# A change to a kernel

A Trainium2 kernel in raw Bass. Each change is traced through the code before it is run; then its result is given, and at the end why.

## The inputs

From the reference program:

~~~python
D_MODEL = 1024
BATCH = 1
SEQ = 512
DEPTH = 1
HEAD_DIM = 128
N_HEADS = D_MODEL // HEAD_DIM
GDN_HEADS = N_HEADS // 2
NSA_HEADS = N_HEADS - GDN_HEADS
GDN_WIDTH = GDN_HEADS * HEAD_DIM
NSA_WIDTH = NSA_HEADS * HEAD_DIM
GDN_CONV = 4
GDN_CHUNK = 64
CMP_BLOCK = 32
CMP_STRIDE = 16
SEL_BLOCK = 64
N_SELECT = 16
WINDOW = 512
Q_BLOCK = 128
D_FF = 2816
FFN_CONV = 3
N_GATES = 3
IN_SPLITS = (GDN_WIDTH, GDN_WIDTH, GDN_WIDTH, GDN_WIDTH, GDN_HEADS, GDN_HEADS,
             NSA_WIDTH, HEAD_DIM, HEAD_DIM, HEAD_DIM, HEAD_DIM, HEAD_DIM, HEAD_DIM,
             N_GATES * NSA_HEADS)
N_IN = 4 * GDN_WIDTH + 2 * GDN_HEADS + NSA_WIDTH + 6 * HEAD_DIM + N_GATES * NSA_HEADS
EPS = 1e-6
NEG_INF = -1e30
FORCE_BONUS = 1e4
CHUNK = 64
N_META = 16
META_PAD = (CHUNK - N_META % CHUNK) % CHUNK
RMS_EPS = 1e-6
GLA_HEADS = 4
GLA_DK = D_MODEL // 8
GLA_DV = D_MODEL // 4
GLA_GATE_RANK = 16
GLA_GATE_NORM = 16.0
GLA_QK = GLA_HEADS * GLA_DK
GLA_VW = GLA_HEADS * GLA_DV
def setup_inputs(seed=0):
    out = dict(first_inputs(seed))
    for name, value in second_inputs(seed + 1).items():
        if name != "x":
            out[name + "_2"] = value
    return out
def setup_inputs(seed=0):
    import zlib
    import numpy as np
    out = dict(_drawn_inputs(seed))
    spreads = {}
    factors = {'norm1_w': 4.274,
     'gdn_out_norm_w': 5.154,
     'nsa_q_norm_w': 8.0,
     'nsa_k_norm_cmp': 29.367,
     'nsa_k_norm_slc': 8.0,
     'nsa_k_norm_win': 8.0,
     'cmp_k_pos': 8.0,
     'cmp_v_pos': 61.259,
     'norm2_w': 3.692,
     'ffn_conv_b': 3.82,
     'gla_b_gate_2': 2.83,
     'gla_norm_w_2': 98.561,
     'ssd_d_2': 200.0,
     'ssd_norm_w_2': 182.304,
     'ln_final_w_2': 22.825,
     'ln_mix_w_2': 3.583,
     'ssd_conv_b_2': 32.753,
     'ln_ffn_w_2': 64.0}
    for name, (base, spread) in spreads.items():
        noise = np.random.default_rng([zlib.crc32(name.encode()), seed]).standard_normal(out[name].shape)
        drawn = base * np.exp(spread * noise) if base else spread * noise
        out[name] = __import__('jax').numpy.asarray(drawn.astype(out[name].dtype))
    for name, factor in factors.items():
        out[name] = (out[name] * factor).astype(out[name].dtype)
    return out
~~~

## The kernel

This version passes the check below. Parts that the changes do not touch are left out, as marked.

~~~python
import concourse.bass as bass
from concourse import mybir
from contextlib import ExitStack
F32 = mybir.dt.float32
R32 = mybir.dt.float32r
U32 = mybir.dt.uint32
B16 = mybir.dt.bfloat16
ALU = mybir.AluOpType
ACT = mybir.ActivationFunctionType
AX = mybir.AxisListType
M, A_, S_ = ALU.mult, ALU.add, ALU.subtract
NEG = -1e30
# ... lines 13 to 19 left out
    def wait_ge(self, mark, v):
        v += mark.base
        if v > self.met.get(mark.sem.name, 0):
            self.e.wait_ge(mark.sem, v)
            self.met[mark.sem.name] = v
    def then_inc(self, ins, mark):
        ins.then_inc(mark.sem, 1)
        self.sent[mark.name] = self.sent.get(mark.name, 0) + 1
        self.end = (mark, self.sent[mark.name])
    def settle(self):
        self.wait_ge(*self.end)
CHAINS = [
    [("ada_w", 2), ("w1", 24), ("at_s", 48), ("kV_mm", 3), ("ff", 68), ("qk_mm", 12), ("glo_mm", 2), ("vt_mm", 16),
     ("gk_t", 4), ("up_mm", 8), ("dt_mm", 1), ("x_mm", 48), ("gb_mm", 8), ("usk", 12), ("us", 8), ("w2", 8),
     ("wq_mm", 16), ("u_t", 128), ("v_mm", 63), ("vd", 8)],
# ... lines 35 to 46 left out
    [("cvs", 12), ("dc_a", 4), ("at_ex", 48), ("c_o", 4), ("fs", 22), ("qk_a", 4), ("vt", 16), ("ga", 16), ("pj_x",
     48), ("gbs", 8), ("mh", 8), ("stg", 96)],
    [("hid", 2), ("me_a", 2), ("g0_sc", 5), ("go_sq", 4), ("fhi", 22), ("gln", 2), ("ge", 8), ("oh", 8), ("dt_x",
     3), ("pj_z", 32)],
    [("me_sq", 1), ("u_sq", 15), ("at_pt", 48), ("go_rt", 4), ("ge_x", 4), ("cv2s", 24)],
    [("u_sr", 5), ("g1_sc", 5), ("go_hi", 4), ("gk_x", 4), ("pj_t", 16)],
    [("w1a", 10), ("g0_ex", 1), ("g2_sc", 5), ("go_c", 8), ("pj_tM", 4)],
# ... lines 54 to 61 stand in the diff
    [("ve_end", 9), ("ijw", 3)],
    [("w1v", 2), ("blk", 2), ("u_rc", 5), ("at_mx", 48), ("state", 3), ("go_lo", 4), ("fg", 22), ("gcum", 1),
     ("gkn", 4), ("ol", 8), ("cv2", 24), ("ml", 8), ("ab", 96)],
    [("cv", 12), ("tm", 5), ("at_p", 48), ("c_vn", 3), ("flo", 22), ("ge_d", 4), ("dt_av", 1), ("xe", 32)],
    [("u_fin", 15), ("at_lo", 16), ("go_m", 4), ("rd", 16), ("gk_d", 4), ("ss", 32)],
    [("me_v", 2), ("kc", 2), ("me_h", 1), ("g0_dv", 21), ("ge_n", 4), ("pj_cb", 4)],
    [("dc_v", 3), ("g1_dv", 21), ("gk_c", 4), ("xd", 32)],
# ... lines 69 to 99 left out
def together(*gens):
    for _ in weave(*gens):
# ... lines 102 to 115 left out
def bc(ap, n):
    a = ap.unsqueeze(2)
    return a.to_broadcast([a.shape[0], a.shape[1], n])
def rep(ap, n):
    a = ap.unsqueeze(1)
    return a.to_broadcast([a.shape[0], n, a.shape[2]])
def flat(ap):
    return ap.rearrange("p a b -> p (a b)")
# ... lines 124 to 129 left out
def const_array():
# ... lines 131 to 152 left out
    for name, a in parts:
        CONST[name] = (off, a.shape[1])
        off += a.shape[1]
    return np.concatenate([a.astype(np.float32) for _, a in parts], axis=1)
# ... lines 157 to 214 left out
def _build(nc, D, ctx):
    s = Sems(nc, ctx)
    def sb(name, shape, dt=F32, c=ctx):
        return c.enter_context(nc.sbuf_tensor(name, shape, dt))
    cst = sb("cst", [128, D["consts"].shape[1]])
    C = {k: cst[:, o:o + n] for k, (o, n) in CONST.items()}
    cols = sb("cols", [128, D["cols"].shape[1]])
# ... lines 222 to 240 left out
    bank = [ctx.enter_context(nc.psum_tensor(f"bank{i}", [128, 512], F32)) for i in range(8)]
# ... lines 242 to 251 left out
    def norm_bufs(i, c):
        return ([sb(f"nt{j}_{i}", [128, 512], F32, c) for j in range(2)],
                [sb(f"nq{j}_{i}", [128, 512], F32, c) for j in range(3)],
# ... lines 255 to 260 left out
    with ExitStack() as ar:
# ... lines 262 to 282 left out
        with ExitStack() as a2:
# ... lines 284 to 287 left out
            PC = sb("PC", [32, 128], F32, a2)
# ... lines 289 to 305 left out
    with ExitStack() as ar:
        oT = sb("oT", [128, 8, 512], F32, ar)
        qk = sb("qk", [128, 8, 512], F32, ar)
        with ExitStack() as am:
# ... lines 310 to 312 left out
            G = sb("G", [128, 4, 512], F32, am)
            kdt = sb("kdt", [128, 2, 512], F32, am)
            msk = sb("msk", [128, 1024], U32, am)
            vm = sb("vm", [16, 1024], F32, am)
# ... lines 317 to 327 left out
    lt, ltm = flat(oT[:, 0:4, :]), oT[:, 4, 0:64]
    g2w = oT[0:16, 5, :]
    glo = flat(oT[:, 6:8, :])[0:16, 0:528]
# ... lines 331 to 371 left out
    dtx, al2, xsm = xd[:, 0:160], flat(sg[:, :, :])[:, 0:256], flat(dg[:, :, :])[0:16, :]
    with ExitStack() as ar:
        sb("choice_lists", [128, 7040], F32, ar)
        pqT = sb("pqT", [128, 16, 512], F32, ar)
        sall = sb("sall", [128, 4, 16, 128], F32, ar)
    IN_SALL = {0: 0, 1: 1, 2: 3, 3: 2}
    gsel = sb("gsel", [128, 2, 128], U32)
    with ExitStack() as ar:
        s_ = sb("s_", [128, 16, 128], F32, ar)
        sr = sb("sr", [128, 128], F32, ar)
        top = sb("top", [128, 16, 16], F32, ar)
        tix = sb("tix", [128, 16, 16], U32, ar)
        tops = [top, cols[:, 0:256].rearrange("p (n k) -> p n k", n=16), top, top]
        tixs = [tix, cst[:, 256:512].bitcast(U32).rearrange("p (n k) -> p n k", n=16), tix, tix]
        Ah = [sb(f"Ah{j}", [128, 4, 128], F32, ar) for j in range(2)]
        Bh = [sb(f"Bh{j}", [128, 4, 128], F32, ar) for j in range(2)]
        ub = [sb(f"ub{j}", [128, 1024], F32, ar) for j in range(2)]
        stage = [sb(f"stage{j}", [128, 128, 64], F32, ar) for j in range(2)]
        gst = [sb(f"gst{j}", [128, ND], F32, ar) for j in range(2)]
    past = CONST["notfirst"][0]
    sel = cst[:, past:past + 384].rearrange("p (c k) -> p c k", c=3)
    red8 = cst[:, past + 384:past + 400].rearrange("p (c k) -> p c k", c=2)
    dot = flat(mT[:, :, :])
    by_h8 = lambda ap: ap.rearrange("p (h k) -> p h k", h=8)
# ... lines 396 to 402 stand in the diff
    eq = flat(s_[:, 0:8, :]).bitcast(B16).rearrange("p (a n) -> p a n", a=16)
    place = cst[:, CONST["lvl0"][0]:CONST["lvl0"][0] + 1024].bitcast(B16).rearrange("p (a n) -> p a n", a=16)
    with ExitStack() as ar:
        gv = [sb(f"gv{j}", [128, 2, ND], F32, ar) for j in range(3)]
        wv = [sb(f"wv{j}", [128, 6, 2, 64], F32, ar) for j in range(3)]
        sb("past_choice", [128, 128], F32, ar)
        sb("ub_kept", [128, 2048], F32, ar)
        ph = [sb(f"ph{j}", [128, 2, ND], R32, ar) for j in range(2)]
        pl = [sb(f"pl{j}", [128, 2, ND], R32, ar) for j in range(2)]
        with ExitStack() as a2:
            ub += [sb(f"ub{j}", [128, 1024], F32, a2) for j in range(2, 6)]
        ub += [flat(s_[:, 8 * j:8 * j + 8, :]) for j in range(2)]
# ... lines 415 to 417 left out
        fin = sb("fin", [128, 8, 512], F32, ar)
# ... lines 419 to 421 left out
    SLOT = {(n, i): k for k, (n, i, _, _) in enumerate(plan)}
# ... lines 423 to 439 left out
    def high(a, q):
# ... lines 441 to 445 left out
        a.then_inc(a.e.activation(wh[q % 2][:, 0:n], ring[k % 4][:, 0:n], ACT.Copy), s("whi"))
# ... lines 447 to 471 left out
    def end_sc(a):
        a.then_inc(a.e.activation(dots[:, 0:1], C["ones"][:, 0:1], ACT.Copy), s("sc_end"))
# ... lines 474 to 478 left out
    def mm(p, out, pairs, start=True, stop=True, check=True):
        for i, (l, r) in enumerate(pairs):
            ins = p.e.matmul(out, l, r, start=start and i == 0, stop=stop and i == len(pairs) - 1,
                             skip_group_check=not check)
        return ins
    def mm3(p, out, pairs, start=True, stop=True, check=True):
        each = []
        for (ah, al), (bh, bl) in pairs:
            each += [(ah, bh), (ah, bl), (al, bh)]
        return mm(p, out, each, start, stop, check)
    def tr(p, out, in_):
        k = in_.shape[0]
# ... lines 491 to 524 left out
    def run(g):
        for _ in g:
# ... lines 527 to 532 left out
    def on_all_rows(p, out, r):
        for j in range(4):
            ins = p.e.matmul(out[:, 128 * j:128 * j + 128], r[:, j:j + 1].to_broadcast([128, 128]), ident, start=j == 0,
# ... lines 536 to 589 left out
    def norm_high(a, i, shift=None):
        nt, nq, nr = nb[i]
        for k in range(8):
            a.wait_ge(s("nq"), 8 * i + k + 1)
            if shift is None:
                ins = a.e.activation(hh[:, k, 16:528], nq[k % 3][:, :], ACT.Copy)
# ... lines 596 to 604 left out
    def norm_ve(v, i, src, wcol, shift=None, out=None):
# ... lines 606 to 615 left out
        for k in range(8):
            if out is not None:
                v.then_inc(stt(v.e, out[:, k, :], src[:, k, :], wcol[:, k:k + 1], bank[6][:, :], M, M), s("fin"))
# ... lines 619 to 630 left out
    def ada_ve(v, i, k0, k1):
# ... lines 632 to 636 left out
        for k in range(k0, k1):
# ... lines 638 to 642 left out
            v.then_inc(ins, s("ada_sum") if k == 7 else s("ve"))
        gone("ada", i, s("ada_sum"), ada_at[i])
    def ada_pe(p, i):
        p.wait_ge(s("ada_sum"), ada_at[i])
# ... lines 647 to 708 left out
    def units_pe(p, x):
# ... lines 710 to 712 left out
        for j in range(lo, hi):
            T, c = unit[j][0].shape[1], 4 * (j - lo)
# ... lines 715 to 720 left out
    def units_all(p, x):
        lo, hi = UNITS[x]
        p.wait_ge(s("u_sr"), x + 1)
        for j in range(lo, hi):
            T, c = unit[j][0].shape[1], 4 * (j - lo)
# ... lines 726 to 729 left out
            else:
                ins = p.e.matmul(bank[4 + j % 3][:, 0:T], ur[0:T, c:c + 1].to_broadcast([T, 128]), ident[0:T, 0:T],
                                 start=True, stop=True)
            p.then_inc(ins, s("u_all"))
    def units_square(a, x):
        for j in range(*UNITS[x]):
# ... lines 736 to 738 left out
            a.then_inc(a.e.activation(rs[j % 4][:, 0:src.shape[1]], src, ACT.Square), s("u_sq"))
    def units_at(x):
        lo, hi = UNITS[x]
        T = unit[lo][0].shape[1]
        return (slice(0, 128), slice(0, 4 * (hi - lo)), unit[lo][1]) if T == 512 else (slice(0, T), slice(0, 1), unit[lo][1])
    def units_root(a, x):
        r, c, _ = units_at(x)
# ... lines 746 to 755 left out
    def units_scale(v, x):
        for j in range(*UNITS[x]):
            src, _, fac = unit[j]
            v.wait_ge(s("u_all"), j + 1)
            v.then_inc(stt(v.e, src, src, fac, bank[4 + j % 3][:, 0:src.shape[1]], M, M), s("u_fin"))
# ... lines 761 to 785 left out
        v.then_inc(v.e.tensor_tensor(blk[:, 0:16, :], src[:, :, 0:31], bc(pos[:, 0:16], 31), A_), s("ve"))
# ... lines 787 to 791 left out
    def decay_pe(p):
        g16 = flat(sm["g"][:, :, :])
# ... lines 794 to 815 left out
    def decay_ve(v):
# ... lines 817 to 828 left out
        v.then_inc(v.e.tensor_copy(flat(sm["gc"][:, :, :]), bank[3][:, 0:16]), s("ve"))
        v.then_inc(v.e.tensor_copy(flat(sm["gt"][:, :, :]), bank[3][:, 16:32]), s("ve"))
# ... lines 831 to 845 left out
    def meta_high(a):
        a.wait_ge(s("me_v"), 2)
        a.then_inc(a.e.activation(hh[:, :, 0:16], q16[:, :, :], ACT.Copy), s("me_a"))
# ... lines 849 to 862 left out
    def win1_pe(p):
        for n in dense(p, "win1", 0, 24, 2, 8, hk, h_ready(0), lambda n: bank[n % 3][:, :],
# ... lines 865 to 878 left out
            for x, at in enumerate((8, 12, 17, 19, 22)):
                if n == at:
# ... lines 881 to 883 left out
                if n == at + 2:
# ... lines 885 to 901 left out
    def win1_sc(a):
# ... lines 903 to 928 left out
        for n in range(14, 24):
            a.wait_ge(s("w1"), n + 1)
            if n < 16:
                ins = a.e.activation(kk2[:, n - 14, :], bank[n % 3][:, :], ACT.Copy)
            elif n < 20:
                ins = a.e.activation(nsq[:, n - 16, :], bank[n % 3][:, :], ACT.Copy)
# ... lines 935 to 1053 left out
    def lane_pe(p, j):
        t = chunk(j)
        for _ in range(j):
            yield
        for i, what in enumerate(LANE):
# ... lines 1059 to 1064 left out
            elif what == "g":
                ins = four(p, ps, lambda h: [(sm["g"][:, j, h:h + 1].to_broadcast([128, 128]), C["upper"])])
            elif what == "beta":
                ins = four(p, ps, lambda h: [(sm["beta"][:, j, h:h + 1].to_broadcast([128, 128]), ident)])
# ... lines 1069 to 1086 left out
    def lane_sc(a, j):
        t, sc = chunk(j), s(f"g{j}_sc")
        ps = quad(bank[j][:, :])
        def by_head(out, by, last):
            for h in range(4):
                ins = a.e.activation(out[:, h, :], ps[:, h, :], ACT.Copy, scale=sm[by][:, j, h:h + 1])
            a.then_inc(ins, sc if last else s("sc"))
        for _ in range(j):
            yield
        for i, what in enumerate(LANE):
# ... lines 1097 to 1110 left out
            elif what == "X0":
                a.then_inc(a.e.activation(t["X"], ps, ACT.Copy), sc)
            elif what == "w":
                a.then_inc(a.e.activation(t["wT"][:, :, :], ps, ACT.Copy), sc)
            else:
                a.then_inc(a.e.activation(t["u"][:, :, :], ps, ACT.Copy), sc)
    def lane_ve(v, j):
        t, dv = chunk(j), s(f"g{j}_dv")
        ps = quad(bank[j][:, :])
        tt = v.e.tensor_tensor
        AT, XT, Y, X = t["AT"][:, :, :], t["XT"][:, :, :], t["Y"][:, :, :], t["X"]
        for _ in range(j):
# ... lines 1123 to 1154 left out
    CHAIN_AT = {x: n for n, x in enumerate(CHAIN) if x}
    def chain_pe(p):
        lanes_read(p)
        for at in CHAIN:
            yield
            if at is None:
                continue
            what, mt = at
# ... lines 1163 to 1178 left out
            elif what == "norm":
# ... lines 1180 to 1182 left out
                p.then_inc(column_sums(p, bank[3], flat(t["XT"][:, :, :]), True), s("go_mm"))
# ... lines 1184 to 1188 left out
    def chain_high(a, x):
# ... lines 1190 to 1195 left out
        ins = a.e.activation(wh[q % 2][:, c], ring[k % 4][:, c], ACT.Copy)
# ... lines 1197 to 1205 left out
    def chain_sc(a):
        for n in range(len(CHAIN)):
# ... lines 1208 to 1210 left out
            for mt in range(4):
                t, at = chunk(mt), CHAIN_AT["norm", mt]
                if n == CHAIN_AT["out", mt]:
                    a.wait_ge(s("co_mm"), mt + 1)
                    a.then_inc(a.e.activation(t["out"], quad(bank[2][:, :]), ACT.Copy), s("c_o"))
                    a.settle()
                    a.then_inc(a.e.activation(t["XT"][:, :, :], t["out"], ACT.Square), s("go_sq"))
                if n == at + 1:
                    a.wait_ge(s("go_rc"), mt + 1)
                    a.then_inc(a.e.activation(gor[:, mt, :], gor[:, mt, :], ACT.Sqrt), s("go_rt"))
                if n == CHAIN_AT["all", mt] + 1:
                    a.wait_ge(s("go_m"), mt + 1)
                    a.then_inc(a.e.activation(hh[:, 0:4, 16 + 128 * mt:144 + 128 * mt], t["out"], ACT.Copy), s("go_hi"))
    def chain_ve(v):
        tt = v.e.tensor_tensor
        for n, step in enumerate(CHAIN):
# ... lines 1227 to 1229 left out
            for mt in range(4):
                t, at = chunk(mt), CHAIN_AT["norm", mt]
# ... lines 1232 to 1246 left out
                if n == at:
# ... lines 1248 to 1251 left out
                    v.then_inc(v.e.reciprocal(r, r), s("go_rc"))
# ... lines 1253 to 1278 left out
    def attn_pe(p):
        for n in range(51):
# ... lines 1281 to 1305 left out
            if n >= 5 and n % 3 == 2:
# ... lines 1307 to 1314 left out
                pairs = [(vcmp[0:31, :], PC[0:31, 0:128])]
                pairs += [(tm[:, j, 128 * b:128 * b + 128], PT[b][:, 128 * j:128 * j + 128])
                          for b in range(2) for j in range(mt + 1)]
                p.then_inc(mm(p, pm[:, 128:256], pairs, check=False), s("at_pv"))
# ... lines 1319 to 1323 left out
    def attn_sc(a):
        for n in range(51):
# ... lines 1326 to 1332 left out
            if 2 <= n < 50:
# ... lines 1334 to 1338 left out
                if br == 0:
                    ins = a.e.activation(PC[0:31, 0:128], bank[6][0:31, 0:128], ACT.Copy)
                else:
                    ins = a.e.activation(PT[br - 1][:, 0:L], bank[6][:, 0:L], ACT.Copy)
                a.then_inc(ins, s("at_pt"))
            if n >= 5 and n % 3 == 2:
# ... lines 1345 to 1347 left out
                a.then_inc(a.e.activation(hh[:, 4 + h, 16 + 128 * mt:144 + 128 * mt], pm[:, 128:256], ACT.Copy), s("at_hi"))
# ... lines 1349 to 1359 left out
                v.then_inc(v.e.tensor_reduce(s4[:, 0:1], ps[:, 0:span_of(n)], AX.X, ALU.max), s("ve"))
# ... lines 1361 to 1404 left out
    def ff_read(z):
        if z < 8:
            return s("r1"), z + 1
        half, n = divmod(z - 8, 30)
        return (s("fc"), 22 * half + n + 1) if n < 22 else (s("rd"), 8 * half + n - 21)
# ... lines 1410 to 1435 left out
    def ffn_sc(a):
        arrive(a, 3)
        r1 = lambda k: (s("r1"), k + 1)
        for i in range(3):
            next_high(a, "wout1", i)
            for k in (2 * i, 2 * i + 1):
                norm_square(a, 1, x1, k, r1)
# ... lines 1443 to 1449 left out
        for half in range(2):
            for n in range(22):
                t = 22 * half + n
                if n % 2 == 0:
                    a.wait_ge(s("fc"), t + 1)
                    a.then_inc(a.e.activation(fcv[t % 6][:, :], fcv[t % 6][:, :], ACT.Silu), s("fs"))
                else:
# ... lines 1457 to 1459 left out
                    a.then_inc(a.e.activation(ffh[:, n // 2, :], fcv[t % 6][:, :], ACT.Copy), s("fhi"))
# ... lines 1461 to 1478 left out
    def ffn_ve(v):
        arrive(v, 3)
        v.wait_ge(s("x1"), 16)
        for n in range(8):
            res_ve(v, n, n, 16, s("r1"))
# ... lines 1484 to 1489 left out
        for half in range(2):
            for n in range(22):
# ... lines 1492 to 1500 left out
                v.then_inc(stt(v.e, c[:, 2:512], ps[:, 0:510], w[:, 0:1], c[:, 2:512], M, A_), s("fc"))
# ... lines 1502 to 1518 left out
    def gla_in_pe(p):
        p.wait_ge(s("me_h"), 1)
        for i in range(4):
            w = tiles(take(p, "qk2", i), 2, 8)
            for y in range(2):
# ... lines 1524 to 1533 left out
                elif n >= 4:
                    for x in range(2):
                        m = 2 * n - 8 + x
                        if m >= 4:
                            p.wait_ge(s("qk_v"), m - 3)
# ... lines 1539 to 1541 left out
        for x in range(2):
            p.wait_ge(s("qk_v"), 5 + x)
            p.then_inc(mm3(p, bank[4 + x][:, 0:264], [(w(0, k), hk2(k, x)) for k in range(8)]), s("glo_mm"))
        gone("glow", 0, s("glo_mm"), 2)
        def decays():
            p.wait_ge(s("g2w"), 16)
            for h in range(4):
                p.wait_ge(*((s("glo"), 2) if h < 2 else (s("G"), h - 1)))
                p.then_inc(mm(p, bank[4 + h % 2][:, :], [(g2w[:, 128 * h:128 * h + 128], glo[:, 16:528])]), s("G_mm"))
            for h in range(4):
                ins = mm(p, bank[7][:, 256 + 16 * h:272 + 16 * h], [(g2w[:, 128 * h:128 * h + 128], glo[:, 0:16])],
                         check=False)
            p.then_inc(ins, s("G_mm"))
        for i in range(4):
# ... lines 1556 to 1563 left out
            if i == 0:
                p.wait_ge(s("qk_v"), 8)
                decays()
            elif i == 1:
                p.wait_ge(s("G"), 5)
            else:
                p.wait_ge(s("vm"), i - 1)
            p.then_inc(mm3(p, bank[6 + i % 2][:, 0:256], [(mk(k), w(k)) for k in range(8)]), s("vm_mm"))
            gone("v2", i, s("vm_mm"), i + 1)
    def gla_in_sc(a):
        arrive(a, 4)
        for n in range(4):
            a.wait_ge(s("qk_mm"), n + 1)
            a.then_inc(a.e.activation(qk[:, n, :], bank[n % 4][:, :], ACT.Copy, scale=128 ** -0.5), s("qk_a"))
# ... lines 1578 to 1583 left out
        for i in range(4):
            for j in range(4):
                a.wait_ge(s("vt_mm"), 4 * i + j + 1)
                a.then_inc(a.e.activation(vt[:, j, 256 * i:256 * i + 256], bank[j][:, 0:256], ACT.Copy), s("vt"))
# ... lines 1588 to 1596 left out
    def gla_in_ve(v):
# ... lines 1598 to 1600 left out
        for m in range(8):
            n, ps = 4 + m // 2, bank[4 + m % 4]
            v.wait_ge(s("qk_mm"), 5 + m)
            if m % 2 == 0:
                v.then_inc(v.e.tensor_copy(km[:, n - 4, :], ps[:, 0:16]), s("ve"))
                v.then_inc(v.e.tensor_copy(qk[:, n, 0:248], ps[:, 16:264]), s("qk_v"))
            else:
                v.then_inc(v.e.tensor_copy(qk[:, n, 248:512], ps[:, 0:264]), s("qk_v"))
            if m % 4 == 3:
                next_low(v, "qk2", n // 2)
        for x in range(2):
            v.wait_ge(s("glo_mm"), x + 1)
            v.wait_ge(s("xsp"), 16)
            v.then_inc(v.e.tensor_copy(glo[:, 264 * x:264 * x + 264], bank[4 + x][0:16, 0:264]), s("glo"))
        next_low(v, "glow", 0)
        for h in range(4):
            v.wait_ge(s("G_mm"), h + 1)
            v.then_inc(ts(v.e, G[:, h, :], bank[4 + h % 2][:, :], cc["bgate"][:, h:h + 1], A_), s("G"))
# ... lines 1619 to 1621 left out
        v.then_inc(ins, s("G"))
        first = gprep_ve(v, 0)
        for i in range(4):
            v.wait_ge(s("vm_mm"), i + 1)
            v.then_inc(v.e.tensor_copy(vm[:, 256 * i:256 * i + 256], bank[6 + i % 2][0:16, 0:256]), s("vm"))
# ... lines 1627 to 1635 left out
    def logs_sc(a):
        a.wait_ge(s("xsp"), 16)
        a.wait_ge(s("G"), 5)
        parts = ((lt, flat(G[:, :, :])), (ltm, flat(Gm[:, :, :])))
# ... lines 1640 to 1647 left out
    def logs_ve(v):
        parts = ((lt, flat(G[:, :, :])), (ltm, flat(Gm[:, :, :])))
# ... lines 1650 to 1656 left out
        for h in range(4):
            v.then_inc(v.e.tensor_tensor_scan(G[:, h, :], C["notfirst"], lt[:, 512 * h:512 * h + 512], 0.0, M, A_),
# ... lines 1659 to 1664 left out
    def gprep_sc(a, h):
# ... lines 1666 to 1668 left out
        a.then_inc(a.e.activation(eG, G[:, h, :], ACT.Exp), s("ge"))
        a.then_inc(a.e.activation(eN, G[:, h, :], ACT.Exp, scale=-1.0), s("ge"))
# ... lines 1671 to 1678 left out
    def gprep_ve(v, h):
        tt = v.e.tensor_tensor
        qh, kh, qe = qk[:, h, :], qk[:, 4 + h, :], E[f"qe{h % 2}"][:, :]
        Gh3 = by8(G[:, h, :])
# ... lines 1683 to 1692 left out
        v.then_inc(v.e.tensor_copy(glg[h % 2][:, :].unsqueeze(2), by8(eG)[:, :, 63:64]), s("ve"))
        v.settle()
        v.then_inc(tt(by8(eN), Gh3[:, :, 63:64].to_broadcast([128, 8, 64]), Gh3, S_), s("ge_d"))
# ... lines 1696 to 1707 left out
    def gscan_pe(p):
        p.wait_ge(s("vm"), 4)
# ... lines 1710 to 1728 left out
        for h in range(5):
# ... lines 1730 to 1740 left out
            if here:
# ... lines 1742 to 1748 left out
                p.then_inc(mm(p, bank[1][:, 0:256], [(kdmt[:, :], vm[:, 256 * h:256 * h + 256])]), s("gS0_mm"))
# ... lines 1750 to 1790 left out
    def gscan_sc(a):
        def copied(b, dv):
            a.wait_ge(s("go_mm2"), 2 * b + dv + 1)
            a.then_inc(a.e.activation(oT[:, 2 * b + dv, :], bank[4 + dv][:, :], ACT.Copy), s("go_c"))
# ... lines 1795 to 1823 left out
        for k in range(8):
            a.wait_ge(s("om"), k + 1)
            a.then_inc(a.e.activation(oh[:, k, :], oT[:, k, :], ACT.Copy), s("oh"))
            yield
        yield
    def gscan_ve(v):
# ... lines 1830 to 1894 left out
        for k in range(9):
            if k < 8:
# ... lines 1897 to 1899 left out
                v.then_inc(v.e.tensor_tensor(oT[:, k, :], oT[:, k, :], og[:, k, :], M), s("om"))
# ... lines 1901 to 1904 left out
    def gates_pe(p):
        for t in range(16):
# ... lines 1907 to 1911 left out
            else:
                p.wait_ge(s("vm"), t + 3)
# ... lines 1914 to 1936 left out
    def upgla_pe(p):
        run(dense(p, "upgla", 0, 8, 2, 8, lambda k: (oh[:, k, :], ol[:, k, :]), lambda k: (s("ol"), k + 1),
                  lambda n: bank[n % 4][:, :], lambda n: (s("up"), n - 3) if n >= 4 else None, s("up_mm"), 0))
# ... lines 1940 to 1950 left out
    def gla_ve(v):
# ... lines 1952 to 1955 left out
        for n in range(8):
            v.wait_ge(s("up_mm"), n + 1)
            v.then_inc(v.e.tensor_tensor(ya[:, n, :], ya[:, n, :], bank[n % 4][:, :], M), s("up"))
# ... lines 1959 to 1969 left out
    def dense_read(p, T):
        if T < 0:
            p.wait_ge(s("up"), 7 + T)
# ... lines 1973 to 1982 left out
    def project_pe(p, T):
# ... lines 1984 to 1991 left out
        if T == 6:
            p.wait_ge(s("up"), 8)
            p.wait_ge(s("dt_av"), 1)
            p.then_inc(mm(p, bank[3][:, 0:160], [(C["cum64"], flat(av[:, :, :]))], check=False), s("dt_c"))
            p.then_inc(mm(p, bank[3][:, 160:320], [(C["same64"], flat(av[:, :, :]))], start=False, check=False), s("dt_c"))
# ... lines 1997 to 2058 left out
    def project_sc(a, T):
        g, i = (T - 1) // 20, (T - 1) % 20
        if 0 <= T - 1 < 80:
            ps = bank[(T - 1) % 2]
            if i < 12:
# ... lines 2064 to 2067 left out
                else:
                    a.wait_ge(s("raw0"), 2)
                a.then_inc(a.e.activation(raw[n % 2][:, 3 + 264 * x:267 + 264 * x], ps[:, 0:264], ACT.Copy), s("pj_x"))
# ... lines 2071 to 2096 left out
    def decays_sc(a, T):
        x = dtx.rearrange("p (a b) -> p a b", a=5)
        if T == 1:
            a.wait_ge(s("dt_v"), 1)
# ... lines 2101 to 2108 left out
        if T == 8:
            a.wait_ge(s("dt_v"), 2)
            a.then_inc(a.e.activation(x, x, ACT.Exp), s("sc"))
            a.then_inc(a.e.activation(eac[:, :, :], ac[:, 0:4, :], ACT.Exp), s("sc"))
        if T == 9:
            a.wait_ge(s("dt_e"), 1)
            a.then_inc(a.e.activation(flat(eal[:, :, :]), bank[5][:, 0:256], ACT.Exp), s("dt_x"))
    def project_turn_sc(a, g, i):
        xsg, Bt, ps = sets[g % 2]["xsg"], sets[g % 2]["Bt"], bank[2]
        if i in (6, 8, 10, 12):
# ... lines 2119 to 2122 left out
            a.then_inc(a.e.activation(xsg[:, :, 128 * n:128 * n + 128], quad(ps[:, :]), ACT.Copy), s("pj_t"))
        elif i == 14:
# ... lines 2125 to 2129 left out
            a.then_inc(a.e.activation(xsm, ps[0:16, :], ACT.Copy), s("pj_tM"))
        elif i == 16:
            a.wait_ge(s("tB_mm"), g + 1)
            a.then_inc(a.e.activation(Bt[:, :, :], quad(ps[:, :]), ACT.Copy), s("pj_tB"))
        elif i == 18:
# ... lines 2135 to 2137 left out
            a.then_inc(a.e.activation(Bm[:, :], ps[0:16, 0:128], ACT.Copy), s("pj_tBm"))
    def project_ve(v, T):
        tt = v.e.tensor_tensor
# ... lines 2141 to 2160 left out
        if T < 80 and i == 15:
            half = lambda ap, q: ap.rearrange("p (m c t) -> p m c t", m=4, c=2)[:, :, q, :]
            v.wait_ge(s("cv2s"), 6 * g + 6)
            for q in range(2):
                v.then_inc(v.e.tensor_copy(half(sets[g % 2]["CTm"][:, q, :], q), half(CTg[:, 16:528], q)), s("ctm"))
# ... lines 2166 to 2168 left out
    def decays_ve(v, T):
        tt = v.e.tensor_tensor
        x = dtx.rearrange("p (a b) -> p a b", a=5)
        a2 = al2.rearrange("p (a b) -> p a b", a=4)
        if T == 1:
# ... lines 2174 to 2179 left out
            v.then_inc(tt(dtt[0:16, 4, :], bank[4][0:16, 128:160], cc["dtb2"][0:16, :], A_), s("dt_v"))
# ... lines 2181 to 2190 left out
        if T == 7:
            v.wait_ge(s("dt_c"), 2)
            v.then_inc(v.e.tensor_copy(flat(ac[:, :, :]), bank[3][:, 0:160]), s("ve"))
            v.settle()
            v.then_inc(ts(v.e, nac[:, :, :], ac[:, 0:4, :], -1.0, M), s("ve"))
            v.then_inc(tt(dtx, bank[3][:, 160:320], flat(ac[:, :, :]), S_), s("dt_v"))
# ... lines 2197 to 2203 left out
            v.then_inc(v.e.tensor_copy(te[:, 8, :], x[:, 4, :]), s("ve"))
    def scan_pe(p, t, o):
# ... lines 2206 to 2212 left out
        def inter(q):
            c = 2 * j + q
            p.wait_ge(s("ss"), 8 * g + c + 1)
            if q == 0:
                p.wait_ge(s("ctm"), 2 * g + 2)
# ... lines 2218 to 2224 left out
        elif o == 0:
# ... lines 2226 to 2231 left out
            for q in range(2):
                for h in range(4):
                    hx = 8 * g + 4 * q + h
                    ins = mm(p, bank[3 + q][:, 128 * h:128 * h + 128],
                             [(av[:, j, hx:hx + 1].to_broadcast([128, 128]), C["cum64"])], start=h == 0, check=False)
# ... lines 2237 to 2268 left out
    def scan_sc(a, t, o):
# ... lines 2270 to 2289 left out
        elif j == 3 and fin_at(g, o):
            for n in fin_at(g, o):
# ... lines 2292 to 2296 left out
                a.then_inc(a.e.activation(fin_place(g, n)[:, 0, :], fin_bank(g, n)[:, :], ACT.Copy,
# ... lines 2298 to 2306 left out
        tt = v.e.tensor_tensor
# ... lines 2308 to 2392 left out
    def ssd_ve(v):
        for r in raw:
            v.then_inc(v.e.memset(r[:, 0:3], 0.0), s("raw0"))
# ... lines 2396 to 2441 left out
    def out2_sc(a):
        for i in range(6):
            next_high(a, "upssd", i)
        for n in range(8):
            a.wait_ge(s("gm"), n + 1)
            a.then_inc(a.e.activation(hh[:, n, 16:528], mt[n % 3][:, :], ACT.Copy), s("mh"))
# ... lines 2448 to 2450 left out
        r2 = lambda k: (s("r2"), k + 1)
        for i in range(3):
            next_high(a, "wout2", i)
            for k in (2 * i, 2 * i + 1):
                norm_square(a, 3, x2, k, r2)
        norm_square(a, 3, x2, 6, r2)
        norm_table(a)
        norm_square(a, 3, x2, 7, r2)
# ... lines 2459 to 2462 left out
    def out2_ve(v):
        tt = v.e.tensor_tensor
# ... lines 2465 to 2471 left out
        for n in range(8):
# ... lines 2473 to 2476 left out
            v.then_inc(tt(m, m, ya2[:, n, :], A_), s("gm"))
# ... lines 2478 to 2484 left out
        for n in range(8):
            v.wait_ge(s("w2"), n + 1)
            v.then_inc(tt(x2[:, n, :], x2[:, n, :], ob[n][:, :], A_), s("r2"))
# ... lines 2488 to 2494 left out
    def score_part(p, n):
        if n == 0:
            p.wait_ge(s("subk"), 16)
        p.wait_ge(s("pq"), n + 1)
        if n >= 4:
            p.wait_ge(s("sco"), n - 3)
        for j in range(4):
            x = IN_SALL[j]
            ins = mm(p, bank[4 + n % 4][:, 128 * x:128 * x + 128], [(pqT[:, n, 128 * j:128 * j + 128], s_[:, n, :])],
                     start=j == 0, check=False)
        p.then_inc(ins, s("sco_mm"))
    def score_pe(p):
        for n in dense(p, "wq", 0, 16, 2, 8, hk, h_ready(3), lambda n: bank[n % 4][:, :],
                       lambda n: (s("pq"), n - 3) if n >= 4 else None, s("wq_mm"), 0):
            if n >= 2:
                score_part(p, n - 2)
        score_part(p, 14)
        score_part(p, 15)
# ... lines 2513 to 2518 stand in the diff
                scores_sc(a, n - 2)
# ... lines 2520 to 2526 stand in the diff
        a.then_inc(a.e.activation(sall[:, :, n, :], quad(bank[4 + n % 4][:, :]), ACT.Copy), s("sco"))
    def top16(v, vals, idx, src, scratch):
        v.settle()
        v.then_inc(v.e.max(vals[:, 0:8], src), s("ve"))
        v.settle()
        v.then_inc(v.e.max_index(idx[:, 0:8], vals[:, 0:8], src), s("ve"))
        v.then_inc(v.e.match_replace(scratch, vals[:, 0:8], src, -3e38), s("ve"))
        v.settle()
        v.then_inc(v.e.max(vals[:, 8:16], scratch), s("ve"))
        v.settle()
        v.then_inc(v.e.max_index(idx[:, 8:16], vals[:, 8:16], scratch), s("ve"))
    def early_ve(v, n):
# ... lines 2539 to 2572 stand in the diff
            v.wait_ge(s("sload"), 16 * (j - EARLY + 1))
            for n in range(16):
                top16(v, top[:, n, :], tix[:, n, :], s_[:, n, :], sr[:, 0:128])
                if n % 2:
                    yield
# ... lines 2578 to 2598 stand in the diff
            v.then_inc(ts(v.e, digit[x], pix[:, :, :], by, op), s("ve"))
        v.settle()
        by_kh = lambda ap: ap.rearrange("p (k h) -> p h k", h=8)
        v.then_inc(stt(v.e, by_kh(paf[0]), digit[1], -12.0, digit[0], A_, ALU.max), s("ve"))
        v.then_inc(stt(v.e, digit[2].bitcast(F32), pix[:, :, :], 64.0, digit[2], ALU.is_lt, M), s("ve"))
        v.settle()
        v.then_inc(tt(by_kh(paf[1]), digit[2].bitcast(F32), digit[3], A_), s("ve"))
        yield
        for c in range(2):
# ... lines 2608 to 2612 left out
            v.then_inc(tt(e4, e4, keys[:, c].unsqueeze(2).to_broadcast([128, 16, 16, 8]), M), s("ve"))
# ... lines 2614 to 2620 left out
            v.then_inc(tt(by_h8(sel[:, c, :]), by_kh(eq[:, 0, :]), by_kh(eq[:, 1, :]), A_), s("seld"))
            yield
        w3 = sel[:, 2, :].rearrange("p (h k) -> p h k", h=8)
        v.then_inc(tt(w3, best[:, :, :], best[:, :, 0:1].to_broadcast([128, 8, 16]), S_), s("wdf"))
        v.wait_ge(s("wex"), j + 1)
        v.then_inc(v.e.tensor_reduce(red8[:, 0, :], w3, AX.X, A_), s("ve"))
# ... lines 2627 to 2635 left out
    def top_sy(y, j):
        if j >= EARLY:
            y.wait_ge(s("seld"), 2 * j)
# ... lines 2639 to 2644 left out
    def hot_pe(p, j):
# ... lines 2646 to 2658 left out
        for t, q in quads(j):
# ... lines 2660 to 2662 left out
            for z in range(4):
                ins = mm(p, bank[5 + t % 3][:, 128 * z:128 * z + 128], [(Ah[t % 2][:, z, :], Bh[t % 2][:, z, :])],
# ... lines 2665 to 2668 left out
    def hot_sc(a, j):
        for _ in range(5):
# ... lines 2671 to 2674 left out
        for t, q in quads(j):
# ... lines 2676 to 2679 left out
            a.then_inc(a.e.activation(place[:, :, 4 * (q % 16):4 * (q % 16) + 4].rearrange("p j t -> p t j"),
                                      quad(bank[5 + t % 3][:, :]), ACT.Copy), s("stg"))
            yield
        yield
    def hot_ve(v, j):
        for _ in range(3):
# ... lines 2686 to 2691 left out
        for t, q in quads(j):
            if t >= 2:
                v.wait_ge(s("ab_mm"), t - 1)
            v.e.tensor_tensor(Bh[t % 2][:, :, :], rep(C["iota"], 4), bc(ijw[:, 1, 4 * q:4 * q + 4], 128), ALU.is_equal)
            for z in range(4):
                k = 4 * q + z
                ins = v.e.tensor_scalar(Ah[t % 2][:, z, :], C["iota"], ijw[:, 0, k:k + 1], ijw[:, 2, k:k + 1],
# ... lines 2699 to 2701 left out
        for _ in range(3):
# ... lines 2703 to 2721 left out
    def choose(turn, top, hot, rows, start):
        yield from turn
        yield from top(0)
        yield from top(1)
        yield from weave((hot(1), 1), (top(2), 0.75), (rows(ROWS[0], ROWS[1]), 0.4))
        yield from weave((hot(2), 1), (top(3), 0.75), (rows(ROWS[1], ROWS[2]), 0.4))
# ... lines 2728 to 2730 left out
    def turn_idle():
        for _ in range(8):
            yield
    def rows_idle(n0, n1):
        for _ in range(n0, n1):
# ... lines 2736 to 2786 left out
        next_low(v, "u", 63)
    def u_sy(y):
        for t in range(128):
            if t % 2 == 0:
                loads(y, "u", t // 2, t // 2 + 1)
            yield
# ... lines 2793 to 2799 stand in the diff
        a.wait_ge(s("ssp0"), 16)
        together((u_sc(a), 1), (choose_sc(a), CHOOSE))
    def experts_ve(v):
        arrive(v, 9)
        next_low(v, "u", 0)
        together((u_ve(v), 1), (choose_ve(v), CHOOSE))
    vbank = [bank[(4 + d) % 8] for d in range(8)]
# ... lines 2807 to 2829 left out
    def upper(a, i):
# ... lines 2831 to 2833 left out
        a.then_inc(a.e.activation(ph[i % 2][:, :, :], gv[i % 3][:, :, :], ACT.Copy), s("ph"))
# ... lines 2835 to 2846 left out
    def turn_sc(a):
        yield
        yield
        for x in range(2):
            a.wait_ge(s("hT_mm"), x + 1)
            a.then_inc(a.e.activation(hT[:, 4 * x:4 * x + 4, :], quad(bank[4 + x][:, :]), ACT.Copy), s("hT"))
        for _ in range(6):
# ... lines 2854 to 2859 left out
    def gather_po(g):
        g.wait_ge(s("gsel"), 2)
        for n in range(256):
            if n == RT:
                g.wait_ge(s("wst0"), WST[0])
            if n == ROWS[2] + 2:
                g.wait_ge(s("seld"), 8)
# ... lines 2867 to 2873 left out
            g.e.indirect_dma_start(ub[b][:, :], None, D["urow" if n < 128 else "vrow"],
                                   bass.IndirectOffsetOnAxis(gsel[:, 0, n % 128:n % 128 + 1], 0)
                                   ).then_inc(s(f"ub{b}").sem, 16)
    GATHER_AT = [range(RU + (256 - RU) * i // 61, RU + (256 - RU) * (i + 1) // 61) if i < 61 else () for i in range(64)]
    def gather_ve(v, n):
        b, m = ub_of(n), n % 128
        u = ub[b][:, :]
        if n == 0:
            v.wait_ge(s("hT"), 2)
        v.wait_ge(s(f"ub{b}"), 16 * (sum(ub_of(k) == b for k in range(n)) + 1))
# ... lines 2884 to 2905 left out
    def start_idle():
        for _ in range(7):
            yield
    def start_sy(y):
# ... lines 2910 to 2912 left out
        for _ in range(4):
# ... lines 2914 to 2916 left out
    def start_sc(a):
        for _ in range(6):
# ... lines 2919 to 2922 left out
    def start_ve(v):
        for _ in range(5):
# ... lines 2925 to 2963 left out
    def v_ve(v):
# ... lines 2965 to 2979 left out
        norm_ve(v, 4, x3, cc["lnfin"], out=fin)
    def v_sy(y):
# ... lines 2982 to 2988 left out
        for d in range(8):
            y.wait_ge(s("fin"), d + 1)
            y.e.dma_start(D["out"][:, d, :], fin[:, d, :]).then_inc(s("out").sem, 16)
# ... lines 2992 to 3028 left out
    def sync(e):
# ... lines 3030 to 3054 left out
        y.e.dma_start(xd_, x1[:, :, :]).then_inc(s("xsp").sem, 16)
        arrive(y, 4)
        y.e.dma_start(msk[:, :], D["masks"]).then_inc(s("msk").sem, 16)
        y.wait_ge(s("xsp"), 16)
# ... lines 3059 to 3077 left out
        for n in range(8):
            y.wait_ge(s("up"), n + 1)
# ... lines 3080 to 3089 left out
        y.wait_ge(s("ctm"), 8)
# ... lines 3091 to 3113 left out
        y.wait_ge(s("gm"), 8)
        y.e.dma_start(s_[:, :, :], D["subk"][0].rearrange("p (a n) -> p a n", a=16)).then_inc(s("subk").sem, 16)
        y.wait_ge(s("r2"), 8)
        y.e.dma_start(xd_, x2[:, :, :]).then_inc(s("xsp").sem, 16)
        loads(y, "wq", 1, 8)
        y.wait_ge(s("sco"), 16)
        for j in (2, 3):
            y.e.dma_start(sd_[j], flat(sall[:, IN_SALL[j], :, :])).then_inc(s(f"ssp{j % 2}").sem, 16)
        together((u_sy(y), 1), (choose_sy(y), CHOOSE))
# ... lines 3123 to 3133 left out
def _layout(I):
    import numpy as np
    f = {k: np.asarray(v) for k, v in I.items()}
    g = {k: (v[0] if v.shape[0] == 1 else v) for k, v in f.items()}
    def fm(W, per):
        K, N = W.shape
        a = W.reshape(K // 128, 128, N // 128 // per, per, 128)
        return np.ascontiguousarray(a.transpose(2, 1, 3, 0, 4)).reshape(N // 128 // per, 128, -1)
    def tmj(W, n):
        K, N = W.shape
# ... lines 3144 to 3161 left out
    up = g["ffn_w_up"].reshape(1024, 2, 22, 128).transpose(0, 2, 1, 3).reshape(1024, 5632)
    o["wup"] = fm(up, 2)
# ... lines 3164 to 3210 left out
    for name, a in parts:
        COLS[name] = (off, a.shape[1])
        off += a.shape[1]
    o["cols"] = np.ascontiguousarray(np.concatenate([a for _, a in parts], axis=1))
# ... lines 3215 to 3218 left out
def kernel(**inputs):
# ... lines 3220 to 3226 left out
    for name, a in arrays.items():
        D[name] = nc.dram_tensor("in_" + name, a.shape, _mybir.dt.from_np(a.dtype), kind="ExternalInput").ap()
# ... lines 3229 to 3233 left out
~~~

## The check

Each version is built for the chip and then run in the instruction-level simulator with its race detector on. The run must end, and the outputs must be finite and agree with the reference within bounds. A version can fail by a data race, a semaphore race, a deadlock, NaN or inf, wrong values, a read of memory that it has not written, or a refusal by the build. The simulator fills memory that was never written with NaN and refuses most reads of bytes that still belong to an earlier tile. The race detector takes semaphore waits and drains, with what follows from them, as order. Queue order serves between TensorE's matmuls and transposes, except in the row-tile case below; on another engine it does not order a compute instruction's write after an earlier compute instruction's read, whatever the distance. It also counts as data races, when nothing orders them, two engines on one PSUM bank and 32-partition quadrant, reads included; two matmuls from different row tiles of one tiling mode into one bank and quadrant; and two Pool instructions in which different Q7 cores both read or both write the same 16 partitions, the cores being counted from each operand's start partition. A wait on an engine's compute instruction covers its earlier compute instructions. Most reads of SBUF or PSUM bytes last written under another tensor's name are refused, padding included.

## Change 1, to the kernel above

~~~diff
--- before.py
+++ after.py
@@ -54,8 +54,8 @@
     [("at_hi", 16), ("gsq", 8), ("pj_tB", 4)],
     [("g1_ex", 1), ("g3_sc", 5), ("grt", 4), ("pj_tBm", 4)],
     [("g2_ex", 1), ("g3_ex", 1), ("sga", 16)],
-    [("ve", 1261), ("fin", 8)],
-    [("ada_sum", 22), ("go_rc", 4), ("r1", 8), ("fc", 44), ("qk_v", 8), ("glo", 2), ("G", 5), ("vm", 4), ("om", 8), ("up", 8), ("raw0", 2), ("dt_v", 2), ("ctm", 8), ("gm", 8), ("r2", 8), ("pq", 16), ("seld", 8),
+    [("ve", 1289), ("fin", 8)],
+    [("ada_sum", 22), ("go_rc", 4), ("r1", 8), ("fc", 44), ("qk_v", 8), ("glo", 2), ("G", 5), ("vm", 4), ("om", 8), ("up", 8), ("raw0", 2), ("dt_v", 2), ("ctm", 8), ("gm", 8), ("r2", 8), ("seld", 8),
      ("gw", 64), ("fr", 8)],
     [("mods", 1), ("nq", 32), ("wdf", 4), ("pl", 64)],
     [("h", 32), ("wsel", 4)],
@@ -396,7 +396,10 @@
     spare = hlu[:, :, 16:16 + GT]
     ijw = spare[:, 0:3, :]
     paf = [spare[:, 3 + c, 0:64].bitcast(B16) for c in range(2)]
-    best, pix = by_h8(spare[:, 5, :]), by_h8(spare[:, 6, :].bitcast(U32))
+    bests = [by_h8(Bh[0][:, 2 * j, :]) for j in range(2)] + [by_h8(spare[:, 5, :])] * 2
+    pixs = [by_h8(Bh[0][:, 2 * j + 1, :].bitcast(U32)) for j in range(2)] + [by_h8(spare[:, 6, :].bitcast(U32))] * 2
+    early = [[ub[0][:, 112 * h:112 * h + 112] for h in range(8)],
+             [flat(Ah[h // 4][:, :, :])[:, 112 * (h % 4):112 * (h % 4) + 112] for h in range(8)]]
     hT = hhu[:, :, 16:16 + GT]
     cand = flat(s_[:, 0:7, :]).rearrange("p (h c) -> p h c", h=8)
     digit = [by_h8(s_[:, 8 + x, :].bitcast(U32)) for x in range(4)]
@@ -2513,6 +2516,10 @@
     def score_sc(a):
         arrive(a, 8)
         for n in range(16):
+            if n == 0:
+                a.wait_ge(s("xsp"), 32)
+            a.wait_ge(s("wq_mm"), n + 1)
+            a.then_inc(a.e.activation(pqT[:, n, :], bank[n % 4][:, :], ACT.Copy), s("pq"))
             if n >= 2 and n % 2 == 0:
                 next_high(a, "wq", n // 2 - 1)
             if n >= 2:
@@ -2520,7 +2527,6 @@
         next_high(a, "wq", 7)
         scores_sc(a, 14)
         scores_sc(a, 15)
-        a.wait_ge(s("xsp"), 32)
         end_sc(a)
     def scores_sc(a, n):
         a.wait_ge(s("sco_mm"), n + 1)
@@ -2539,34 +2545,49 @@
         v.wait_ge(s("sco"), n + 1)
         for j in range(2):
             top16(v, tops[j][:, n, :], tixs[j][:, n, :], sall[:, IN_SALL[j], n, :], sr[:, 0:128])
+    def early_pairs_ve(v, j, h):
+        v.settle()
+        pairs = tops[j][:, 2 * h:2 * h + 2, :]
+        for a0, a1, nb_, at in ((0, 4, 16, 0), (4, 16, 4, 64)):
+            shape = [128, a1 - a0, nb_]
+            v.then_inc(v.e.tensor_tensor(early[j][h][:, at:at + (a1 - a0) * nb_].rearrange("p (a b) -> p a b", b=nb_),
+                                         pairs[:, 0, a0:a1].unsqueeze(2).to_broadcast(shape),
+                                         pairs[:, 1, 0:nb_].unsqueeze(1).to_broadcast(shape), A_), s("ve"))
+        top16(v, bests[j][:, h, :], pixs[j][:, h, :], early[j][h], sr[:, 0:112])
+    def early_turn_ve(v, n):
+        early_ve(v, n)
+        if n == 1:
+            v.wait_ge(s("xsp"), 32)
+        if n % 2:
+            for j in range(2):
+                if n // 2 < EARLY_HEADS[j]:
+                    early_pairs_ve(v, j, n // 2)
     def score_ve(v):
         arrive(v, 8)
         v.then_inc(v.e.tensor_copy(place, bc(C["iota"][:, 0:16], 128)), s("ve"))
         for n in range(16):
-            v.wait_ge(s("wq_mm"), n + 1)
-            v.wait_ge(s("xsp"), 32)
-            v.then_inc(v.e.tensor_copy(pqT[:, n, :], bank[n % 4][:, :]), s("pq"))
             if n % 2:
                 next_low(v, "wq", n // 2)
             if n >= 3:
-                early_ve(v, n - 3)
+                early_turn_ve(v, n - 3)
         for n in range(13, 16):
-            early_ve(v, n)
+            early_turn_ve(v, n)
         end_ve(v)
     EARLY = 2
+    EARLY_HEADS = 8, 4, 0, 0
     def top_idle(j):
-        for _ in range((11 if j >= EARLY else 0) + 1 + 8 + 1 + 6 + 1):
+        for _ in range((11 if j >= EARLY else 0) + 8 - EARLY_HEADS[j] + 1 + 1 + 6 + 1):
             yield
     def top_sc(a, j):
         w3 = sel[:, 2, :].rearrange("p (h k) -> p h k", h=8)
-        for _ in range((11 if j >= EARLY else 0) + 1 + 8 + 1 + 6):
+        for _ in range((11 if j >= EARLY else 0) + 8 - EARLY_HEADS[j] + 1 + 1 + 6):
             yield
         a.wait_ge(s("wdf"), j + 1)
         a.then_inc(a.e.activation(w3, w3, ACT.Exp), s("wex"))
         yield
     def top_ve(v, j):
         tt = v.e.tensor_tensor
-        top, tix = tops[j], tixs[j]
+        top, tix, best, pix = tops[j], tixs[j], bests[j], pixs[j]
         if j >= EARLY:
             for _ in range(3):
                 yield
@@ -2578,21 +2599,27 @@
         v.settle()
         if j == 0:
             v.wait_ge(s("hT_mm"), 2)
-        pairs = top[:, :, :].rearrange("p (h c) k -> p h c k", c=2)
-        for a0, a1, nb_, at in ((0, 4, 16, 0), (4, 16, 4, 64)):
-            shape = [128, 8, a1 - a0, nb_]
-            v.then_inc(tt(cand[:, :, at:at + (a1 - a0) * nb_].rearrange("p h (a b) -> p h a b", b=nb_),
-                          pairs[:, :, 0, a0:a1].unsqueeze(3).to_broadcast(shape),
-                          pairs[:, :, 1, 0:nb_].unsqueeze(2).to_broadcast(shape), A_), s("ve"))
-        v.settle()
+        if j >= EARLY:
+            pairs = top[:, :, :].rearrange("p (h c) k -> p h c k", c=2)
+            for a0, a1, nb_, at in ((0, 4, 16, 0), (4, 16, 4, 64)):
+                shape = [128, 8, a1 - a0, nb_]
+                v.then_inc(tt(cand[:, :, at:at + (a1 - a0) * nb_].rearrange("p h (a b) -> p h a b", b=nb_),
+                              pairs[:, :, 0, a0:a1].unsqueeze(3).to_broadcast(shape),
+                              pairs[:, :, 1, 0:nb_].unsqueeze(2).to_broadcast(shape), A_), s("ve"))
+            v.settle()
         keys = flat(top[:, 0:8, :]).bitcast(B16)[:, 0:256].rearrange("p (c a h) -> p c a h", c=2, a=16)
         for c in range(2):
             v.then_inc(v.e.tensor_copy(keys[:, c].rearrange("p a h -> p h a"),
                                        tix[:, :, :].rearrange("p (h c) k -> p h c k", c=2)[:, :, c, :]), s("ve"))
         yield
-        for h in range(8):
-            top16(v, best[:, h, :], pix[:, h, :], cand[:, h, :], sr[:, 0:112])
-            yield
+        if j < EARLY:
+            for h in range(EARLY_HEADS[j], 8):
+                early_pairs_ve(v, j, h)
+                yield
+        else:
+            for h in range(8):
+                top16(v, best[:, h, :], pix[:, h, :], cand[:, h, :], sr[:, 0:112])
+                yield
         v.settle()
         for x, (op, by) in enumerate(((ALU.logical_shift_right, 4), (ALU.logical_shift_right, 2), (ALU.bitwise_and, 12),
                                       (ALU.bitwise_and, 3))):
@@ -2793,7 +2820,7 @@
             y.wait_ge(s("ge_u"), t + 1)
             y.e.dma_start(gd_[t // 2][:, t % 2, :], gst[t % 2][:, :]).then_inc(s(f"gst{t % 2}").sem, 16)
             yield
-    CHOOSE = 1.14
+    CHOOSE = 1.09
     def experts_pe(p):
         together((u_pe(p), 1), (choose_pe(p), CHOOSE))
     def experts_sc(a):
~~~

### Trace

1. The hunks, in order.
 - CHAINS: "ve" goes from 1261 to 1289, and ("pq", 16) leaves the Vector chain.
 - Aliases: `best`/`pix` become `bests`/`pixs`. Entries j = 0, 1 lie in `Bh[0]`, entries 2, 3 in `spare` as before. New `early` lists lie in `ub[0]` (j = 0) and `Ah` (j = 1).
 - `score_sc`: ACT now waits xsp 32 and wq_mm, copies bank[n%4] to pqT and increments pq. The wait on xsp at its end goes.
 - `score_ve`: the pqT copy and its waits go. `early_turn_ve` adds pair sums and top-16 for heads 0-7 of j = 0 and heads 0-3 of j = 1. Yield counts in `top_idle` and `top_sc` change.
 - `top_ve`: candidates are built only for j >= 2. For j < 2 only the missing heads run.
 - `CHOOSE` becomes 1.09.

2. Does 1289 match the increments? `top16` increments "ve" five times. The old code per j had 2 + 8 × 5 = 42. The new code for j < 2 has 8 heads × (2 + 5) = 56. That is +14 for each of two j, +28 in all, and 1261 + 28 = 1289. The base of "fin" is therefore right.

3. Does pq have a legal home? All 16 increments now come from ACT, so it leaves the Vector chain. How `Sems` treats a name outside CHAINS is in left-out lines. Names such as "xsp" and "subk", which DMAs raise by 16, do not stand in the printed engine chains, which suggests separate semaphores. Only PE waits on pq in the printed code: `p.wait_ge(s("pq"), n + 1)` and dense's n - 3. With one incrementing engine, nothing is ambiguous.

4. Can ACT, PE and Vector deadlock in the score phase?
 - n = 0, 1: ACT waits xsp 32, wq_mm 1 and 2, and gives pq 1 and 2. The sync queue issues the second xsp DMA after gm 8 and r2 8, both from the phase before, and ahead of `loads(y, "wq", 1, 8)`. xsp needs nothing from this phase.
 - n = 2: PE issues dense 2, then score_part(0) on pq 1. ACT waits wq_mm 3, gives pq 3, runs `next_high(wq, 0)`, then sco_mm 1 to sco 1.
 - n = 4: PE needs pq 1 and the weights that `next_high(wq, 0)` and `next_low(wq, 0)` supply. Vector issues that low at its n = 1, before any early turn. This takes the reading that a next call prepares the tile two later, which fits the double buffer `wh[q % 2]`.
 - General trip: Vector's early turn at n needs sco n - 2, which ACT gives at its trip n - 1. That needs PE's dense n - 1, whose low came from Vector trip 2*((n-1)//2) - 3, which is earlier.
 - Last: ACT's trip 15 gives pq 16 and sco 14. Then score_part(14), score_part(15), `scores_sc` 14 and 15 follow. No cycle appears.

5. Does Vector's `next_low` lose protection with the wq_mm wait gone? The body of low is left out. A low part needs the high part of its tile, ordered by "whi". ACT makes that high for index i at n = 2i + 2, after wq_mm 2i + 3, so the PE reads of tile i (wq_mm 2i + 2) are behind it. `out2_sc` also calls `next_high` with no wait beside it, so those helpers wait on "gone" themselves.

6. Is pqT safe for ACT? ACT writes SBUF from PSUM in fp32, which is legal, and PE reads pqT after pq n + 1. PE rewrites bank n%4 only after pq n - 3. ACT trails a wq_mm, and wq_mm trails the normalised inputs, so ACT's own older reads are behind the waits too. The x2 spill is behind xsp 32.

7. What do Ah, Bh and ub overlie while pqT and sall live? In words per partition from the common base: gsel 256, s_ 2048, sr 128, top 256, tix 256, Ah 1024, Bh 1024, ub 2048. The sum is 7040, exactly `choice_lists`. pqT therefore starts after ub[1], and nothing live overlaps. If x2 lies there, Vector waits xsp 32 at n = 1 before the first pair write. The earlier `early_ve(0)` writes top after sco 1, which ACT gave after its own xsp wait.

8. Are the lists fully written and in bounds? Rows a 0-3 × 16 give 64 elements at 0, and rows 4-15 × 4 give 48 at 64, 112 in all. ub[0] needs 8 × 112 = 896 of 1024 words, and Ah[h//4] needs 448 of 512. Broadcast shapes are [128, 4, 16] and [128, 12, 4], all starting at partition 0. Each head's 16 values and indices are written before `top_ve` reads them, under the name Bh.

9. Same-engine hazards on Vector: `early_pairs_ve` starts with `v.settle()`, so the two top rows have landed. `top16` settles before reading the sums. The scratch sr is rewritten only after a settle that covers the last `max_index`. The Trainium skill says a Vector DRAIN alone does not make a read after write safe, so these settles are what count, and they are present.

10. Does `keys` destroy top rows still needed? keys takes 256 bf16, the 128 words of `top[:, 0:8, :]`, heads 0-3. For j = 0 all eight heads are done by then. For j = 1 the late heads 4-7 read rows 8-15, which remain. The `v.settle()` above orders the overwrite after the earlier reads.

11. Do Bh and Ah get reused too soon? In `choose`, hot(1) starts after top(1). The last read of best is the subtraction giving wdf. ACT waits wdf and raises wex, and `v.wait_ge(s("wex"), j + 1)` follows. Vector's first write of `Bh[0]` in `hot_ve` is behind that wait. The last Ah list reads are behind the settles in `top16`. top(2), woven with hot(1), uses spare and cand. Gathers into ub[0] wait gsel 2, which must come after a choice, long after the early reads.

12. Do yields still agree? For j = 0: Vector yields once after keys, none for heads, once after digits, six in the comparison part. `top_sc` yields 0 + 0 + 1 + 1 + 6 = 8 before waiting wdf, the same point. For j = 1 both have 12, for j = 2 both 27. The body of `top_sy` is partly left out and its count cannot be read. CHOOSE scales all engines alike.

13. Weighing: the count, the lifetimes and the wait chains close. The riskiest new access is Vector's write of `Bh[0]` in hot(1) over the best and pix of j = 1, closed by the wait on wex. The semaphore lookup for pq and `top_sy` remain as unseen lines. The forecast is a pass.

Verdict before the run: it passes the check (chance of passing: 85 in 100).

### Result

The version passed the check. It also gave the right result on a Trainium2 chip.

## Why change 1 passed

A near version read memory that it had not written, or went out of bounds:

~~~text
RuntimeError: Attempt to read data for sbuf tensor fin (id: 245) accessed memory that's potentially conflicting with
  - stage1 (line 218, 
~~~

From that version to this one:

~~~diff
--- before.py
+++ after.py
@@ -55,5 +55,5 @@
     [("g1_ex", 1), ("g3_sc", 5), ("grt", 4), ("pj_tBm", 4)],
     [("g2_ex", 1), ("g3_ex", 1), ("sga", 16)],
-    [("ve", 1261), ("fin", 8)],
+    [("ve", 1289), ("fin", 8)],
     [("ada_sum", 22), ("go_rc", 4), ("r1", 8), ("fc", 44), ("qk_v", 8), ("glo", 2), ("G", 5), ("vm", 4), ("om", 8), ("up", 8), ("raw0", 2), ("dt_v", 2), ("ctm", 8), ("gm", 8), ("r2", 8), ("seld", 8),
      ("gw", 64), ("fr", 8)],
~~~

The fragile place is the constant `("ve", 1289)`. "ve" and "fin" stand in one chain, and the printed `v += mark.base` shows that a wait on "fin" is offset by the chain base, so the count given for "ve" must equal the increments the code makes.

The change gives j = 0 and j = 1 per-head pair sums. Each head now makes 2 + 5 increments, 56 per j, against 2 + 8 × 5 = 42 before: 14 more for each of two j, 28 in all, and 1261 + 28 = 1289.

The near version left 1261. There `y.wait_ge(s("fin"), d + 1)` waits for 1262 to 1269, values the "ve" increments reach on their own before the first "fin" increment, number 1290. The output DMA may then read `fin[:, d, :]` before `norm_ve` writes it. The message fits: a read of `fin` finds bytes of `stage1`. It does not name the reader, so the output DMA is the likely one.

The deciding rule, that the declared count is the next mark's base, is read from the chain list and `v += mark.base`, since the lines that compute the base are left out; the near version, which differs in this count alone, bears it out, and the refusal comes from the message. The other risk, reuse of `Bh[0]`, closes at `v.wait_ge(s("wex"), j + 1)`.

The trace in hindsight. The forecast was right. Step 2 decided it: 28 more "ve" increments, 1289, so the base of "fin" is right. It did not follow that base to the output DMA, and step 13 ranked `Bh[0]` above it, but the line it checked is the one the near version lacks.



Step 3 on names outside CHAINS, step 5 on `next_low` and `next_high`, part of step 6 on ACT's older reads, and step 12 on `top_sy` and the six comparison yields rested on left-out lines. The simulator pass settles those doubts for the check; the chip run gave the right result.

To carry over. When a change adds or removes increments on a mark that shares a semaphore with a later mark, recount the total and compare it with the declared count; if that is too low, the later mark's waits can be met before its data is written.
